# A change to a kernel

A Trainium2 kernel in raw Bass. Each change is traced through the code before it is run; then its result is given, and at the end why.

## The inputs

From the reference program:

~~~python
D_MODEL = 2048
BATCH = 1
SEQ = 256
DEPTH = 1
DEC_BATCH = 8
DEC_SEQ = 1
PAST_LEN = 1024
PAGE_SIZE = 128
M_HEADS = 4
M_DK = 256
M_DV = 256
M_CHUNK = 64
A_HEADS = 16
A_KV_HEADS = 4
A_HEAD_DIM = 64
A_GROUP = A_HEADS // A_KV_HEADS
WINDOW = 128
A_BLOCK = WINDOW
M_QK_W = M_HEADS * M_DK
M_V_W = M_HEADS * M_DV
A_Q_W = A_HEADS * A_HEAD_DIM
A_KV_W = A_KV_HEADS * A_HEAD_DIM
SPLIT_SIZES = (M_QK_W, M_QK_W, M_V_W, M_V_W, M_HEADS, M_HEADS, A_Q_W, A_KV_W, A_KV_W)
IN_COLS = 2 * M_QK_W + 2 * M_V_W + 2 * M_HEADS + A_Q_W + 2 * A_KV_W
MIX_WIDTH = M_V_W + A_Q_W
N_GROUPS = 4
EXPERTS_PER_GROUP = 8
N_EXPERTS = N_GROUPS * EXPERTS_PER_GROUP
TOP_K = 2
D_EXPERT = 512
MOE_BLOCK = 128
PLE_DIM = 256
EPS = 1e-6
kernel_name = 'hymba_mlstm_swa_hmoe_step'
_drawn_inputs = setup_inputs
def setup_inputs(seed: int = 0) -> dict:
    key = jax.random.key(seed)
    ks = jax.random.split(key, 32)
    f32 = jnp.float32
    def nrm(k, shape, scale):
        return jax.random.normal(k, shape, f32) * scale
    D = D_MODEL
    return {
        'x_prompt': nrm(ks[0], (BATCH, SEQ, D), 1.0),
        'x_sample': nrm(ks[1], (DEC_BATCH, DEC_SEQ, D), 1.0),
        'p_prompt': nrm(ks[2], (DEPTH, BATCH, SEQ, PLE_DIM), 1.0),
        'p_sample': nrm(ks[3], (DEPTH, DEC_BATCH, DEC_SEQ, PLE_DIM), 1.0),
        'state_mlstm_C': nrm(ks[4], (DEPTH, DEC_BATCH, M_HEADS, M_DV, M_DK), 0.1),
        'state_mlstm_n': nrm(ks[5], (DEPTH, DEC_BATCH, M_HEADS, M_DK), 0.5),
        'state_mlstm_m': nrm(ks[6], (DEPTH, DEC_BATCH, M_HEADS), 1.0),
        'state_swa_k': nrm(ks[7], (DEPTH, DEC_BATCH, WINDOW, A_KV_HEADS, A_HEAD_DIM), 1.0),
        'state_swa_v': nrm(ks[8], (DEPTH, DEC_BATCH, WINDOW, A_KV_HEADS, A_HEAD_DIM), 1.0),
        'g_mix': 1.0 + nrm(ks[9], (DEPTH, D), 0.05),
        'w_in': nrm(ks[10], (DEPTH, D, IN_COLS), D ** -0.5),
        'b_igate': nrm(ks[11], (DEPTH, M_HEADS), 0.1),
        'b_fgate': 3.0 + 3.0 * jax.random.uniform(ks[12], (DEPTH, M_HEADS), f32),
        'g_mh': 1.0 + nrm(ks[13], (DEPTH, M_V_W), 0.05),
        'attn_sinks': nrm(ks[14], (DEPTH, A_HEADS), 0.5),
        'w_out': nrm(ks[15], (DEPTH, MIX_WIDTH, D), MIX_WIDTH ** -0.5),
        'g_ffn': 1.0 + nrm(ks[16], (DEPTH, D), 0.05),
        'w_router_g': nrm(ks[17], (DEPTH, D, N_GROUPS), D ** -0.5),
        'b_router_g': nrm(ks[18], (DEPTH, N_GROUPS), 0.01),
        'w_router_e': nrm(ks[19], (DEPTH, D, N_EXPERTS), D ** -0.5),
        'b_router_e': nrm(ks[20], (DEPTH, N_EXPERTS), 0.01),
        'w_gate': nrm(ks[21], (DEPTH, N_EXPERTS, D, D_EXPERT), D ** -0.5),
        'w_up': nrm(ks[22], (DEPTH, N_EXPERTS, D, D_EXPERT), D ** -0.5),
        'w_down': nrm(ks[23], (DEPTH, N_EXPERTS, D_EXPERT, D), D_EXPERT ** -0.5),
        'g_ple': 1.0 + nrm(ks[24], (DEPTH, D), 0.05),
        'w_ple_gate': nrm(ks[25], (DEPTH, D, D), D ** -0.5),
        'w_ple_proj': nrm(ks[26], (DEPTH, PLE_DIM, D), PLE_DIM ** -0.5),
        'g_final': 1.0 + nrm(ks[27], (D,), 0.05),
    }
def setup_inputs(seed=0):
    import zlib
    import numpy as np
    out = dict(_drawn_inputs(seed))
    spreads = {}
    factors = {'attn_sinks': 4.213, 'b_router_g': 3.329, 'b_router_e': 3.255, 'g_ple': 6.6}
    for name, (base, spread) in spreads.items():
        noise = np.random.default_rng([zlib.crc32(name.encode()), seed]).standard_normal(out[name].shape)
        drawn = base * np.exp(spread * noise) if base else spread * noise
        out[name] = __import__('jax').numpy.asarray(drawn.astype(out[name].dtype))
    for name, factor in factors.items():
        out[name] = (out[name] * factor).astype(out[name].dtype)
    return out
~~~

## The kernel

This version passes the check below. Parts that the changes do not touch are left out, as marked.

~~~python
from collections import namedtuple
from contextlib import ExitStack
import numpy as np
import concourse.bass as bass
from concourse import mybir
F32 = mybir.dt.float32
F32R = mybir.dt.float32r
I32 = mybir.dt.int32
ALU = mybir.AluOpType
ACT = mybir.ActivationFunctionType
AX = mybir.AxisListType.X
P = 128
D = 2048
KD = D // P
SEQ, NS = 256, 8
NT = SEQ + NS
TILES = ((0, P), (P, P), (SEQ, NS))
MH, DK = 4, 256
AH, KV, HD = 16, 4, 64
# ... lines 20 to 23 left out
EPS = 1e-6
A_GROUPS = 3
X_GROUPS = 6
O_GROUPS = 4
GW = 512
CK = 4
NCH = KD // CK
SLOTS = 32
PASSES = -(-NT // SLOTS)
RAW = 6
LEAD = 6
SPL = 3
EK = 8
# ... lines 37 to 42 stand in the diff
MQ0, MK0, MV0, MO0 = 12, 20, 28, 36
NPT = 44
C_MQ, C_GATES, C_AQ = 0, 4096, 4104
GROUP_TILES = (AQ0, AQ0 + 4, AK0, MK0, MK0 + 4, MV0, MV0 + 4, MQ0, MQ0 + 4, MO0, MO0 + 4)
Group = namedtuple("Group", "weights col k0 k1 banks")
class Counted:
    def __init__(self, sem):
        self.sem, self.n = sem, 0
    def inc(self, ins, by=1):
        ins.then_inc(self.sem, by)
        self.n += by
        return self.n
def chain(engine, counted):
    def link(ins):
        engine.wait_ge(counted.sem, counted.inc(ins))
    return link
class Core:
    def __init__(self, nc, ctx, groups):
        self.nc, self.ctx = nc, ctx
        self.ps = ctx.enter_context(nc.psum_tensor("ps", [P, 8, 512], F32))
        self.act_chain = Counted(self.sem("act_chain"))
        self.dve_chain = Counted(self.sem("dve_chain"))
        self.pool_chain = Counted(self.sem("pool_chain"))
        self.raw_landed = [self.sem(f"raw_landed{i}") for i in range(NCH)]
        self.raw_free = self.sem("raw_free")
        self.proj_done = self.sem("proj_done")
        self.copied = {"A": self.sem("proj_copied_act"), "V": self.sem("proj_copied_dve")}
        self.groups = groups
# ... lines 71 to 75 left out
        self.scale_ready = self.sem("scale_ready")
        self.turned, self.added = self.sem("turned"), self.sem("added")
        self.turned_banks = 0
        self.norm_sems = [self.sem(f"norm_{n}") for n in
                          "ss_clear squares mean root rows turned stored copied0 copied1".split()]
    def sem(self, name, ctx=None):
        return (ctx or self.ctx).enter_context(self.nc.semaphore(name))
    def sb(self, name, shape, dt=F32, ctx=None):
        return (ctx or self.ctx).enter_context(self.nc.sbuf_tensor(name, shape, dt))
def weight_group(w, col):
    return w.rearrange("(k p) c -> p k c", p=P)[:, :, col]
def load_chunk(core, sp, q):
    g, c, _ = core.chunks[q]
    G = core.groups[g]
    if q >= NCH:
        used, _, last = core.chunks[q - NCH]
        if last:
            sp.wait_ge(core.proj_done, 4 * (used + 1))
        else:
            sp.wait_ge(core.raw_free, sum(not x[2] for x in core.chunks[:q - NCH + 1]))
    k = G.k0 + c * CK
    src = weight_group(G.weights, slice(G.col, G.col + GW))[:, k:k + CK, :]
    sp.dma_start(core.raw[:, q % NCH, :].rearrange("p (k c) -> p k c", k=CK), src).then_inc(core.raw_landed[q % NCH], 16)
def wait_copied(core, engine, g, j):
    own = core.groups[g].banks[j]
    n = sum(x == own for G in core.groups[:g] for x in G.banks)
    engine.wait_ge(core.copied[own], n + sum(x == own for x in core.groups[g].banks[:j + 1]))
def project_chunk(core, pe, xT, q):
    nc, ps = core.nc, core.ps
    g, c, last = core.chunks[q]
    pe.wait_ge(core.raw_landed[q % NCH], 16 * (q // NCH + 1))
# ... lines 107 to 110 left out
    if c == 0 or last:
        for j in range(4):
            if c == 0 and g:
                wait_copied(core, pe, g - 1, j)
            for k in range(CK):
                ins = tile(j, k)
            if last:
                ins.then_inc(core.proj_done, 1)
    else:
        for k in range(CK):
            for j in range(4):
                ins = tile(j, k)
    if not last:
        ins.then_inc(core.raw_free, 1)
def bank_done(core, engine, g, j):
    engine.wait_ge(core.proj_done, 4 * g + j + 1)
def act_banks(core, act, g, dst, func=ACT.Copy):
    for j in range(4):
        if core.groups[g].banks[j] == "A":
            bank_done(core, act, g, j)
            core.nc.scalar.activation(dst(j), core.ps[:, j, 0:NT], func).then_inc(core.copied["A"], 1)
def dve_banks(core, dve, g, dst):
    for j in range(4):
# ... lines 134 to 184 stand in the diff
    u = core.norm_runs
    core.norm_runs += 1
    ss_clear, squares, mean_ready, root_ready, rows_ready, turned, stored = core.norm_sems[:7]
    copied = core.norm_sems[7:9]
    scale_ready = core.scale_ready
    def take(engine, k):
        engine.wait_ge(turned, u * KD + k + 1)
        src, dst = ps[:, k % 8, 0:NT], xT[:, k, :]
        if k % 2 == 0:
            scale = gain_cols[:, k:k + 1] if gain_cols is not None else 1.0
            nc.scalar.activation(dst, src, ACT.Copy, scale=scale).then_inc(copied[0], 1)
        elif gain_cols is not None:
            nc.vector.tensor_scalar(dst, src, gain_cols[:, k:k + 1], None, ALU.mult).then_inc(copied[1], 1)
        else:
            nc.vector.tensor_copy(dst, src).then_inc(copied[1], 1)
    with nc.Block() as block:
        @block.scalar
        def _(act):
            sum_squares(core, act, xn, ss, u)
            if gain_row is None:
                t, n = 2, TILES[2][1]
                act.wait_ge(scale_ready, core.scaled_runs + 1)
                nc.scalar.activation(xn[0:n, t, :], core.x_res[0:n, t, :], ACT.Copy, scale=ss[0:n, t:t + 1]
                                     ).then_inc(rows_ready, 1)
            for k in range(0, KD, 2):
                take(act, k)
        @block.vector
        def _(dve):
            link = chain(dve, core.dve_chain)
            inverse_root(core, dve, link, xn, ss, u)
            if gain_row is None:
                dve.sem_inc(scale_ready, 1)
# ... lines 217 to 230 left out
        def _(pe):
            pe.wait_ge(rows_ready, u * 3 + 3)
            for k in range(KD):
                if k >= 8:
                    pe.wait_ge(copied[k % 2], u * (KD // 2) + (k - 8) // 2 + 1)
                for t, (t0, n) in enumerate(TILES):
                    last = nc.tensor.transpose(ps[:, k % 8, t0:t0 + n], xn[0:n, t, k * P:(k + 1) * P],
                                               core.ident[0:n, 0:n])
                last.then_inc(turned, 1)
        if rows_out is not None:
            @block.sync
            def _(sp):
                sp.wait_ge(rows_ready, u * 3 + 3)
                for t, (t0, n) in enumerate(TILES):
                    sp.dma_start(rows_out[t0:t0 + n, :], xn[0:n, t, :]).then_inc(stored, 16)
                sp.wait_ge(stored, 48)
    if gain_row is None:
        core.scaled_runs += 1
def sum_squares(core, act, scratch, ss, u):
    ss_clear, squares, mean_ready, root_ready = core.norm_sems[:4]
    act.wait_ge(ss_clear, u + 1)
    for t in (0, 2):
        n = TILES[t][1]
        core.nc.scalar.activation(scratch[0:n, t, :], core.x_res[0:n, t, :], ACT.Square,
                                  accum_out=ss[0:n, t:t + 1]).then_inc(squares, 1)
    act.wait_ge(mean_ready, u + 1)
    core.nc.scalar.activation(ss[:], ss[:], ACT.Sqrt).then_inc(root_ready, 1)
def inverse_root(core, dve, link, scratch, ss, u):
    nc = core.nc
    ss_clear, squares, mean_ready, root_ready = core.norm_sems[:4]
    link(nc.vector.memset(ss[:], 1.0))
    dve.sem_inc(ss_clear, 1)
    x = core.x_res[:, 1, :]
    link(nc.vector.tensor_tensor_reduce(scratch[:, 1, :], x, x, 1.0, 0.0, ALU.mult, ALU.add, ss[:, 1:2]))
    dve.wait_ge(squares, u * 2 + 2)
# ... lines 266 to 275 stand in the diff
    t1, t2 = S("t1", [MH, NT]), S("t2", [MH, NT])
    fsum, amax = S("fsum", [MH, SEQ]), S("amax", [MH, SEQ])
    arow = S("arow", [MH, 3, SEQ])
    causal = S("causal", [P, 256])
# ... lines 280 to 300 stand in the diff
            load_chunk(core, sp, NCH)
            sp.wait_ge(q["m_arow"], 1)
            sp.dma_start(core.amax_rows, amax[:]).then_inc(q["m_amax"], 16)
            sp.wait_ge(q["m_amax"], 16)
            sp.dma_start(amax_wide[:].rearrange("p h t -> p (h t)"),
                         core.amax_rows.rearrange("(o h) t -> o (h t)", o=1).to_broadcast([P, MH * SEQ])
# ... lines 307 to 322 stand in the diff
                    c = (kind * 2 + b) * MH
# ... lines 324 to 339 stand in the diff
            nc.scalar.activation(t2[:], t2[:], ACT.Ln, bias=1.0).then_inc(q["m_lf2"], 1)
            act.wait_ge(q["m_arow"], 2)
            nc.scalar.activation(arow[:, 2, :], arow[:, 2, :], ACT.Exp).then_inc(q["m_en"], 1)
            act.wait_ge(q["m_cols"], 1)
            nc.scalar.activation(col[:, 0, :], cols[:, 1].rearrange("p b h -> p (b h)"), ACT.Exp).then_inc(q["m_en"], 1)
            act.wait_ge(q["m_sg1"], 1)
            nc.scalar.activation(sg[:, 6:9, :], sg[:, 6:9, :], ACT.Exp).then_inc(q["m_sg2"], 1)
            for h in range(MH):
                act.wait_ge(q["m_e1"], h + 1)
# ... lines 349 to 363 stand in the diff
            dve.wait_ge(q["m_lf2"], 2)
            link(V.scalar_tensor_tensor(lf[:], t1[:], 0.0, t2[:], ALU.max, ALU.add))
            link(V.tensor_scalar(lf[:], lf[:], -1.0, None, ALU.mult))
            link(V.tensor_scalar(t1[:], gates[:, 0, :], bi[:], None, ALU.add))
            link(V.tensor_tensor_scan(fsum[:], core.ones[0:MH, 0:1].to_broadcast([MH, SEQ]), lf[:, 0:SEQ], 0.0, ALU.mult, ALU.add))
            link(V.tensor_tensor(arow[:, 0, :], t1[:, 0:SEQ], fsum[:], ALU.subtract))
            V.tensor_tensor_scan(amax[:], arow[:, 0, :], arow[:, 0, :], 0.0, ALU.max, ALU.max).then_inc(q["m_arow"], 1)
            dve.wait_ge(q["m_arow"], 1)
            link(V.tensor_copy(mend[:, 0:1], amax[:, SEQ - 1:SEQ]))
            V.tensor_scalar(arow[:, 2, :], arow[:, 0, :], mend[:, 0:1], None, ALU.subtract).then_inc(q["m_arow"], 1)
            link(V.scalar_tensor_tensor(arow[:, 1, :], fsum[:], -1.0, amax[:], ALU.mult, ALU.subtract))
            link(V.tensor_tensor(mend[:, 1:2], mend[:, 0:1], fsum[:, SEQ - 1:SEQ], ALU.add))
            dve.wait_ge(q["m_en"], 1)
            V.tensor_scalar(arow[:, 2, :], arow[:, 2, :], DK ** -0.5, None, ALU.mult).then_inc(q["m_arow"], 1)
# ... lines 378 to 384 stand in the diff
            link(V.tensor_tensor(sg[:, 6, :], sg[:, 0, :], sg[:, 4, :], ALU.subtract))
            link(V.tensor_tensor(sg[:, 7, :], sg[:, 3, :], sg[:, 4, :], ALU.subtract))
            V.tensor_scalar(sg[:, 8, :], sg[:, 5, :], -1.0, None, ALU.mult).then_inc(q["m_sg1"], 1)
            dve.wait_ge(q["m_sg2"], 1)
            link(V.tensor_scalar(sg[:, 7, :], sg[:, 7, :], DK ** -0.5, None, ALU.mult))
            eye = core.ident[0:NS, 0:NS].rearrange("p (b o) -> p b o", o=1).to_broadcast([NS, NS, MH])
            for i, row in enumerate((6, 7)):
# ... lines 392 to 397 stand in the diff
                link(V.scalar_tensor_tensor(et[:, h, 0:256], amax_wide[:, h, :], -1.0, causal[:], ALU.mult, ALU.add))
# ... lines 399 to 406 stand in the diff
    S = lambda name, shape, dt=F32: core.sb(name, shape, dt, ctx)
    kswp = S("kswp", [P, 2, NT])
    avtok = S("avtok", [P, 2, 256])
    aktok = S("aktok", [P, 256])
    new_kv = S("new_kv", [NS, 2, 256])
    mask = S("mask", [P, 256])
    sinks = S("sinks", [P, AH])
# ... lines 414 to 420 left out
    first, after = core.first_chunk[A_GROUPS], core.first_chunk[A_GROUPS + X_GROUPS]
# ... lines 422 to 427 left out
             "s_pT s_pv a_bias s_straight").split()
    q = {n: core.sem(n, ctx) for n in names}
    core.spent = range(min(x.num for x in q.values()), max(x.num for x in q.values()) + 1)
    def span(b):
        return 128 * (b + 1)
    with nc.Block() as block:
# ... lines 434 to 439 stand in the diff
            link(nc.gpsimd.affine_select(out=mask[:], in_=mask[:], compare_op=ALU.is_gt, fill=-BIG,
                                         base=0, pattern=[[1, 256]], channel_multiplier=-1))
            link(nc.gpsimd.memset(spread[:], 0.0))
            link(nc.gpsimd.affine_select(out=spread[:].rearrange("p (b h) -> p b h", b=NS),
                                         in_=spread[:].rearrange("p (b h) -> p b h", b=NS),
                                         compare_op=ALU.not_equal, fill=1.0, base=0,
                                         pattern=[[0, NS], [1, AH]], channel_multiplier=-1))
            pool.sem_inc(q["a_const"], 1)
# ... lines 448 to 469 left out
        def _(pe):
# ... lines 471 to 494 left out
            def turn(u):
                b = u % 2
                pe.wait_ge(q["a_prob"], u + 1)
                if u >= 1:
                    pe.wait_ge(q["a_mixed"], u)
                for i in range(4):
                    for kb in range(b + 1):
                        n = i * 2 + kb
                        last = nc.tensor.transpose(ps[:, 6 + n // 4, (n % 4) * P:(n % 4 + 1) * P],
                                                   sm[:, u % 2, i, kb * P:(kb + 1) * P], core.ident[:])
                last.then_inc(q["a_turn"], 1)
            def values(u):
                g, b = divmod(u, 2)
                pe.wait_ge(q["a_turned"], u + 1)
                for i in range(4):
                    lo = (i % 2) * HD
                    for kb in range(b + 1):
                        last = nc.tensor.matmul(ps[lo:lo + HD, 6, (i // 2) * P:(i // 2 + 1) * P],
                                                avtok[:, kb, g * HD:(g + 1) * HD], prT[:, i * 2 + kb, :],
                                                start=(kb == 0), stop=(kb == b))
                last.then_inc(q["a_pv"], 1)
# ... lines 516 to 562 left out
        def _(act):
# ... lines 564 to 600 left out
            nc.scalar.activation(sT[:].rearrange("p (c a) -> p a c", a=2), ps[:, 4:6, 0:P // 2], ACT.Copy,
                                 scale=HD ** -0.5).then_inc(q["s_sT"], 1)
# ... lines 603 to 665 left out
    src = w["state_mlstm_C"][0, b].rearrange("h (v p) k -> p (h v) k", p=P)
    sp.dma_start(cst[:, b % C_SLOTS, :].rearrange("p (t k) -> p t k", k=DK), src).then_inc(core.state_landed[b % C_SLOTS], 16)
def mlstm(core, w, out, hT, pT, mixT, m, ctx):
    nc, ps = core.nc, core.ps
    S = lambda name, shape, dt=F32: core.sb(name, shape, dt, ctx)
# ... lines 671 to 680 left out
    diag = S("den_diag", [NS, NS, MH])
    vd = S("vd", [P, 8, NS])
    num = S("num", [P, 8, NS])
# ... lines 684 to 686 left out
    et, cols, col, sg, tab, mend, cst = m["et"], m["cols"], m["col"], m["sg"], m["tab"], m["mend"], m["cst"]
# ... lines 688 to 692 left out
    first, after = core.first_chunk[first_group], core.first_chunk[first_group + 2 + O_GROUPS]
# ... lines 694 to 696 left out
    with nc.Block() as block:
# ... lines 698 to 767 left out
        def _(pe):
            def turn(n):
                tile, off, t = jobs[n]
                t0, rows = TILES[t]
                if n >= 4:
                    pe.wait_ge(q["m_rows"], n - 3)
                for i in range(4):
                    last = nc.tensor.transpose(ps[0:rows, 4 + n % 4, i * P:(i + 1) * P],
                                               pT[:, tile + off + i, t0:t0 + rows], core.ident[:])
                last.then_inc(q["m_rowsT"], 1)
# ... lines 778 to 788 left out
            def values(h):
                pe.wait_ge(q["m_wt"], h + 1)
                if h >= 1:
                    pe.wait_ge(q["m_den"], 2 * h)
                for t in range(2):
                    for s in range(t + 1):
                        lhs = et[:, h, t * P:(t + 1) * P] if s == 0 else et[:, h, 256:384]
                        last = nc.tensor.matmul(ps[:, 6 + t, 0:DK + 1], lhs, vaug[:, s, h, :],
                                                start=(s == 0), stop=(s == t))
                last.then_inc(q["m_num"], 1)
# ... lines 799 to 880 left out
        def _(act):
# ... lines 882 to 933 left out
            nc.scalar.activation(vd[:, 0:4, :], ps[:, 4, 480:512].rearrange("p (h b) -> p h b", h=MH), ACT.Sqrt,
                                 scale=1.0 / DK, bias=core.eps[:]).then_inc(q["m_root"], 1)
            partial(3)
        @block.vector
        def _(dve):
# ... lines 939 to 1050 left out
            V.tensor_tensor(nsq[:], num[:], num[:], ALU.mult).then_inc(q["m_sqs"], 1)
# ... lines 1052 to 1059 left out
def out_project(core, w, part, mixT, oT):
    nc, ps = core.nc, core.ps
    first_group = A_GROUPS + X_GROUPS + 2 + O_GROUPS
    with nc.Block() as block:
        @block.sync
        def _(sp):
            for t, (t0, n) in enumerate(TILES):
                src = w["x_prompt"][0, t0:t0 + n, :] if t < 2 else w["x_sample"].rearrange("b s d -> (b s) d")
                sp.dma_start(core.x_res[0:n, t, :], src).then_inc(core.x_landed, 16)
            sp.dma_start(core.gain_row[:], w["g_ffn"].to_broadcast([P, D])).then_inc(core.gain_landed, 16)
            first = core.first_chunk[first_group]
            for q in range(first + NCH, first + O_GROUPS * 2):
                load_chunk(core, sp, q)
        @block.tensor
        def _(pe):
            project_and_turn(core, pe, mixT, oT, first_group, lambda g: wait_copied(core, pe, first_group + g, 3))
        @block.vector
# ... lines 1077 to 1083 stand in the diff
                    bank_done(core, dve, first_group + g, j)
                    nc.vector.tensor_tensor(oT[:, 4 * g + j, :], ps[:, j, 0:NT], part[:, 4 * g + j, :], ALU.add
                                            ).then_inc(core.copied["V"], 1)
            add_turned(core, dve, 3)
    core.turned_banks += 12
def project_and_turn(core, pe, xT, oT, first_group, wait_ready):
    nc, ps = core.nc, core.ps
    def turn(g):
        wait_ready(g)
        for t, (t0, rows) in enumerate(TILES):
            n = 3 * g + t
            if n >= 4:
                pe.wait_ge(core.added, core.turned_banks + n - 3)
            for i in range(4):
                last = nc.tensor.transpose(ps[0:rows, 4 + n % 4, i * P:(i + 1) * P], oT[:, 4 * g + i, t0:t0 + rows],
                                           core.ident[:])
            last.then_inc(core.turned, 1)
# ... lines 1101 to 1107 left out
def add_turned(core, dve, g):
    nc, ps = core.nc, core.ps
    for t, (_, rows) in enumerate(TILES):
# ... lines 1111 to 1113 left out
        nc.vector.tensor_tensor(x, x, ps[0:rows, 4 + n % 4, :], ALU.add).then_inc(core.added, 1)
# ... lines 1115 to 1118 left out
def ring_slot(core, at):
    half = ECH // 2
    part = core.raw[:, 2 * at:2 * at + 2, :] if at < half else core.more[:, 2 * (at - half):2 * (at - half) + 2, :]
    return part.rearrange("p a c -> p (a c)")
def router(core, w, xT, rt, ctx):
    nc, ps = core.nc, core.ps
    S = lambda name, shape, dt=F32: core.sb(name, shape, dt, ctx)
# ... lines 1126 to 1137 left out
    with nc.Block() as block:
        @block.gpsimd
        def _(pool):
# ... lines 1141 to 1144 left out
            link(nc.gpsimd.affine_select(out=valid[:, 2:3], in_=valid[:, 2:3], compare_op=ALU.is_gt, fill=0.0,
                                         base=NS, pattern=[[0, 1]], channel_multiplier=-1))
# ... lines 1147 to 1154 left out
        def _(sp):
            sp.dma_start(wr[:, :, 0:NG], w["w_router_g"][0].rearrange("(k p) c -> p k c", p=P)).then_inc(q["r_loaded"], 16)
            sp.dma_start(wr[:, :, NG:NL], w["w_router_e"][0].rearrange("(k p) c -> p k c", p=P)).then_inc(q["r_loaded"], 16)
            sp.dma_start(br[:, 0:NG], w["b_router_g"]).then_inc(q["r_loaded"], 16)
            sp.dma_start(br[:, NG:NL], w["b_router_e"]).then_inc(q["r_loaded"], 16)
            for t, (t0, n) in enumerate(TILES):
                src = w["p_prompt"][0, 0, t0:t0 + n, :] if t < 2 else w["p_sample"][0].rearrange("b s d -> (b s) d")
                sp.dma_start(core.pin[0:n, t, :], src).then_inc(core.ple_loaded, 16)
            sp.dma_start(core.wp[:], w["w_ple_proj"][0].rearrange("(k p) c -> p k c", p=P)).then_inc(core.ple_loaded, 16)
            for at in range(ECH):
                src, dst = expert_chunk(core, w, at // EI, at % EI, 0, at)
                sp.dma_start(dst, src).then_inc(core.expert_landed[at], 16)
# ... lines 1167 to 1187 left out
        def _(act):
            act.wait_ge(q["p_turned"], 1)
            act.wait_ge(q["r_const"], 1)
            nc.scalar.activation(core.pinT[:, :, 0:NT], ps[:, 6:8, 0:NT], ACT.Copy)
            act.wait_ge(q["r_in1"], 1)
            nc.scalar.activation(a[:], a[:], ACT.Exp).then_inc(q["r_exp1"], 1)
            act.wait_ge(q["r_in2"], 1)
            nc.scalar.activation(c[:, 5, :], c[:, 5, :], ACT.Exp).then_inc(q["r_exp2"], 1)
# ... lines 1196 to 1240 left out
def experts(core, w, rt, rows, ydram, ctx):
    nc, ps = core.nc, core.ps
    S = lambda name, shape, dt=F32: core.sb(name, shape, dt, ctx)
# ... lines 1244 to 1269 left out
    with nc.Block() as block:
        @block.gpsimd
        def _(pool):
            link = chain(pool, core.pool_chain)
            link(nc.gpsimd.memset(xe[:], 0.0))
            for a in range(4):
                own = slice(a * SLOTS, (a + 1) * SLOTS)
# ... lines 1277 to 1286 left out
        def _(dve):
            link = chain(dve, core.dve_chain)
            link(nc.vector.tensor_copy(flag[:], rt["need"][0:1, :]))
        @block.tensor
        def _(pe):
            pe.sem_inc(q["chunk_used"], ECH)
            pe.sem_inc(q["x_turned"], 1)
            pe.sem_inc(q["hot_used"], 1)
# ... lines 1295 to 1495 left out
def tail_stage(core, w, rt, ydram, out_p, out_s, ctx):
    nc, ps = core.nc, core.ps
    S = lambda name, shape, dt=F32: core.sb(name, shape, dt, ctx)
# ... lines 1499 to 1520 left out
    with nc.Block() as block:
        @block.gpsimd
        def _(pool):
            link = chain(pool, core.pool_chain)
            link(nc.gpsimd.memset(ss[:], 0.0))
            link(nc.gpsimd.memset(fs[:], 0.0))
            link(nc.gpsimd.memset(gain_s[:], 0.0))
            pool.sem_inc(q["t_gain"], 1)
# ... lines 1529 to 1580 left out
        def _(pe):
            def turn(m):
                kind, part = early[m]
                pe.wait_ge(q["x_added"], m + 1)
                if m == 6:
                    pe.wait_ge(q["xsT_copied"], 1)
                elif m >= 2:
                    pe.wait_ge(q["xT_copied"], m - 1 - (m > 6))
                for k in range(4):
                    src = xs[:, k * P:(k + 1) * P] if kind == SMP else core.x_res[:, tile[kind], (part * 4 + k) * P:(part * 4 + k + 1) * P]
                    last = nc.tensor.transpose(ps[:, 6 + m % 2, k * P:(k + 1) * P], src, core.ident[:])
                last.then_inc(q["xT_turned"], 1)
# ... lines 1593 to 1653 left out
        def _(act):
            def take(m):
# ... lines 1656 to 1658 left out
                for k in range(4):
                    kk = 4 * part + k
                    ins = nc.scalar.activation(xT[:, kk, t * P:(t + 1) * P], ps[:, 6 + m % 2, k * P:(k + 1) * P], ACT.Copy,
                                               scale=core.gcols[:, 40 + kk:41 + kk])
                ins.then_inc(q["xT_copied"], 1)
            def square(m):
# ... lines 1665 to 1683 left out
            squares = len(early)
            order = [(g, kind) for g in range(4) for kind in (T0, SMP, T1)]
            for n, (g, kind) in enumerate(order):
# ... lines 1687 to 1703 left out
                if g == 3:
                    root(froots[:, kind:kind + 1], 4 + (T0, SMP, T1).index(kind))
                    if kind != SMP:
                        act.wait_ge(q["t_ready"], 4 + (T0, SMP, T1).index(kind))
                        half = y[tile[kind]][:, 0:D // 2]
                        nc.scalar.activation(half, half, ACT.Copy, scale=froots[:, kind:kind + 1]).then_inc(q["y_scaled"], 1)
        @block.vector
        def _(dve):
            link = chain(dve, core.dve_chain)
            V = nc.vector
            def add(m):
# ... lines 1715 to 1718 left out
                else:
                    t = tile[kind]
                    dve.wait_ge(q[f"t_landed{t}{part}"], 16)
                    own = slice(part * GW, (part + 1) * GW)
# ... lines 1723 to 1745 left out
            for n, (g, kind) in enumerate(order):
                dve.wait_ge(q["gate_ready"], n + 1)
                if kind == SMP:
                    own = slice(g * P, (g + 1) * P)
                    o, p, x, gain, dst = gate[:, kind, 0:P], pps[:, own], xs[:, own], gain_s[:, own], ys[:, own]
                else:
                    t, own = tile[kind], slice(g * GW, (g + 1) * GW)
                    o, p, x, gain, dst = gate[:, kind, :], pp[:, t, own], core.x_res[:, t, own], gain_row[:, own], y[t][:, own]
                link(V.tensor_tensor(o, o, p, ALU.mult))
                V.tensor_tensor(x, x, o, ALU.add).then_inc(q["x_updated"], 1)
# ... lines 1756 to 1769 left out
                dve.wait_ge(q["t_ready"], 4 + i)
                dve.wait_ge(q["y_weighted"], n + 1)
                scaled = ys if kind == SMP else y[tile[kind]][:, D // 2:D]
                V.tensor_scalar(scaled, scaled, one, None, ALU.mult).then_inc(q["y_scaled"], 1)
def projection_groups(w):
    def groups(weights, cols, k0, k1, banks):
        return [Group(weights, c, k0, k1, banks) for c in cols]
# ... lines 1777 to 1783 stand in the diff
    with ExitStack() as ctx:
        core = Core(nc, ctx, projection_groups(w))
        core.raw = core.sb("raw", [P, RAW, 2048])
# ... lines 1787 to 1795 stand in the diff
        core.amax_rows = nc.dram_tensor("amax_rows", (MH, SEQ), F32, kind="Internal").ap()
        core.kq_rows = nc.dram_tensor("kq_rows", (NS, 2 * MH * DK), F32, kind="Internal").ap()
        core.ident, core.ones = core.sb("ident", [P, P]), core.sb("ones", [P, P])
        core.upper, core.gcols = core.sb("upper", [P, P]), core.sb("gcols", [P, 56])
        core.eps, core.grows = core.sb("eps", [P, 1]), core.sb("grows", [56, P])
        with ExitStack() as mix:
            S = lambda name, shape: core.sb(name, shape, F32, mix)
            hT, mixT, pT = S("hT", [P, KD, NT]), S("mixT", [P, KD, NT]), S("pT", [P, NPT, NT])
            m = {"cols": S("cols", [P, 3, 2, MH]), "col": S("col", [P, 6, 8]), "sg": S("sg", [NS, 10, MH]),
                 "tab": S("tab", [P, 3, NS, MH]), "mend": S("mend", [MH, 2]), "cst": core.x_res,
# ... lines 1806 to 1816 stand in the diff
                mlstm(core, w, out, hT, pT, mixT, m, s)
            with ExitStack() as s:
                oT = core.sb("oT", [P, KD, NT], F32, s)
                out_project(core, w, hT, mixT, oT)
        core.expert_landed = [core.sem(f"expert_landed{i}") for i in range(ECH)]
        rt = {"slot": core.sb("slot", [P, SLOTS], F32), "ids": core.sb("ids", [P, 3, NE, 2], F32),
              "level": core.sb("level", [P, PASSES], F32), "wt": core.sb("wt_tok", [P, 2, 3], F32),
              "rank": core.sb("rank", [P, 3, NE], F32), "need": core.sb("need", [P, PASSES], F32)}
        core.pin, core.wp = core.sb("pin", [P, 3, PLE]), core.sb("wp", [P, 2, D])
        core.pinT = core.sb("pinT", [P, 2, SEQ + SLOTS])
        core.ple_loaded = core.sem("ple_inputs_loaded")
        core.more = core.sb("more", [P, RAW, 2048])
        core.tail = {"xs": core.gain_row[:, 0:GW], "ybs": core.gain_row[:, GW:3 * GW].rearrange("p (i c) -> p i c", i=2),
                     "pps": core.gain_row[:, 3 * GW:4 * GW], "pp": core.more[:, 0:2, :],
                     "yb": core.more[:, 2:6, :].rearrange("p (t i) d -> p t i d", i=2),
                     "wts": core.sb("wts", [P, 2]), "same": core.sb("same", [P, P]), "xs_landed": core.sem("xs_landed")}
        with ExitStack() as s:
            xn = core.sb("xn2", [P, 3, D], F32, s)
# ... lines 1835 to 1862 left out
~~~

## The check

Each version is built for the chip and then run in the instruction-level simulator with its race detector on. The run must end, and the outputs must be finite and agree with the reference within bounds. A version can fail by a data race, a semaphore race, a deadlock, NaN or inf, wrong values, a read of memory that it has not written, or a refusal by the build. The simulator fills memory that was never written with NaN and refuses most reads of bytes that still belong to an earlier tile.

## Change 1, to the kernel above

~~~diff
--- before.py
+++ after.py
@@ -37,6 +37,7 @@
 EI = 2
 ECH = 3 * EI
 C_SLOTS = 3
+WARM = 14
 NONE = 4096.0
 BIG = 1.0e30
 AQ0, AK0, AV0 = 0, 8, 10
@@ -134,51 +135,6 @@
         if core.groups[g].banks[j] == "V":
             bank_done(core, dve, g, j)
             core.nc.vector.tensor_copy(dst(j), core.ps[:, j, 0:NT]).then_inc(core.copied["V"], 1)
-def constants(core, w):
-    nc = core.nc
-    core.consts_ready = core.sem("consts_ready")
-    core.grows_landed = core.sem("grows_landed")
-    with nc.Block() as block:
-        @block.gpsimd
-        def _(pool):
-            link = chain(pool, core.pool_chain)
-            link(nc.gpsimd.memset(core.wg8[:], 0.0))
-            link(nc.gpsimd.memset(core.ident[:], 0.0))
-            link(nc.gpsimd.memset(core.ones[:], 1.0))
-            link(nc.gpsimd.memset(core.eps[:], EPS))
-            link(nc.gpsimd.affine_select(out=core.ident[:], in_=core.ident[:], compare_op=ALU.not_equal,
-                                         fill=1.0, base=0, pattern=[[-1, P]], channel_multiplier=1))
-            link(nc.gpsimd.affine_select(out=core.upper[:], in_=core.ones[:], compare_op=ALU.is_gt,
-                                         fill=0.0, base=0, pattern=[[1, P]], channel_multiplier=-1))
-            pool.sem_inc(core.consts_ready, 1)
-        @block.sync
-        def _(sp):
-            for t, (t0, n) in enumerate(TILES):
-                src = w["x_prompt"][0, t0:t0 + n, :] if t < 2 else w["x_sample"].rearrange("b s d -> (b s) d")
-                sp.dma_start(core.x_res[0:n, t, :], src).then_inc(core.x_landed, 16)
-            at = 0
-            for name, n in (("g_mix", 16), ("g_mh", 8), ("g_ffn", 16), ("g_ple", 16)):
-                sp.dma_start(core.grows[at:at + n, :], w[name].rearrange("l (k p) -> (l k) p", p=P)
-                             ).then_inc(core.grows_landed, 16)
-                at += n
-            sp.wait_ge(core.consts_ready, 1)
-            for b in range(2):
-                c = C_GATES + b * MH
-                sp.dma_start(core.wg8[:, :, 32 * b:32 * b + MH],
-                             w["w_in"][0].rearrange("(k p) c -> p k c", p=P)[:, :, c:c + MH]).then_inc(core.gates_landed, 16)
-            for q in range(NCH):
-                load_chunk(core, sp, q)
-            sp.wait_ge(core.x_landed, 48)
-        @block.vector
-        def _(dve):
-            dve.wait_ge(core.gcols_turned, 1)
-            nc.vector.tensor_copy(core.gcols[:], core.ps[:, 0, 0:56])
-        @block.tensor
-        def _(pe):
-            pe.wait_ge(core.consts_ready, 1)
-            pe.wait_ge(core.grows_landed, 64)
-            nc.tensor.transpose(core.ps[:, 0, 0:56], core.grows[:], core.ident[0:56, 0:56]
-                                ).then_inc(core.gcols_turned, 1)
 def norm_stage(core, xn, xT, ctx, gain_cols=None, gain_row=None, rows_out=None):
     nc, ps = core.nc, core.ps
     ss = core.sb(f"norm{core.norm_runs}_ss", [P, 3], F32, ctx)
@@ -266,10 +222,15 @@
     nc.vector.tensor_scalar(ss[:], ss[:], 1.0 / D, EPS, ALU.mult, ALU.add).then_inc(mean_ready, 1)
     dve.wait_ge(root_ready, u + 1)
     link(nc.vector.reciprocal(ss[:], ss[:]))
-def mix_project(core, w, hT, pT, m, ctx):
+def mix_project(core, w, hT, mixT, pT, m, ctx):
     nc, ps = core.nc, core.ps
     S = lambda name, shape, dt=F32: core.sb(name, shape, dt, ctx)
     wg8 = core.wg8
+    raw_h = mixT
+    wg = S("wg", [P, KD, 2 * MH])
+    warm = S("warm", [P, 256])
+    squares = S("norm_squares", [P, D])
+    r, r_rows, r_wide = S("norm_r", [P, 3]), S("norm_r_rows", [P, 3, P]), S("norm_r_wide", [P, NT])
     gates = S("gates", [MH, 2, NT])
     bi, bf = S("bi", [MH, 1]), S("bf", [MH, 1])
     lf = S("lf", [MH, NT])
@@ -280,21 +241,44 @@
     amax_wide = S("amax_wide", [P, MH, SEQ])
     diag = S("diag", [NS, 2, NS, MH])
     et, cols, col, sg, tab, mend = m["et"], m["cols"], m["col"], m["sg"], m["tab"], m["mend"]
-    names = ("gates_done m_small m_causal m_lf1 m_lf2 m_arow m_en m_colsT m_cols m_sT m_sg1 m_sg2 m_diag m_tabT "
+    names = ("n_consts n_zero n_warm n_x0 n_x1 n_grows n_gcolsT n_gcols n_wg n_turned n_copied_act n_copied_dve n_squares n_square1 "
+             "n_mean n_root n_rows n_wideT n_wide n_scaled gates_done m_small m_causal m_lf1 m_lf2 m_arow m_en m_colsT m_cols m_sT m_sg1 m_sg2 m_diag m_tabT "
              "m_amax m_e1 m_e2").split()
-    q = {n: core.sem(n) for n in names}
-    core.gates_small = q["m_small"]
+    q = {n: core.sem(n, ctx) for n in names}
+    core.first_spent = range(min(x.num for x in q.values()), max(x.num for x in q.values()) + 1)
     first, after = 0, core.first_chunk[A_GROUPS]
     with nc.Block() as block:
         @block.gpsimd
         def _(pool):
             link = chain(pool, core.pool_chain)
+            nc.gpsimd.memset(warm[:], 1.0).then_inc(q["n_warm"], 1)
+            link(nc.gpsimd.memset(core.ident[:], 0.0))
+            link(nc.gpsimd.affine_select(out=core.ident[:], in_=core.ident[:], compare_op=ALU.not_equal,
+                                         fill=1.0, base=0, pattern=[[-1, P]], channel_multiplier=1))
+            link(nc.gpsimd.memset(r[:], 1.0))
+            pool.sem_inc(q["n_consts"], 1)
+            link(nc.gpsimd.memset(wg8[:], 0.0))
+            link(nc.gpsimd.memset(core.ones[:], 1.0))
+            link(nc.gpsimd.memset(core.eps[:], EPS))
+            pool.wait_ge(q["n_wg"], 16)
+            for b in range(2):
+                link(nc.gpsimd.tensor_copy(wg8[:, :, 32 * b:32 * b + MH], wg[:, :, b * MH:(b + 1) * MH]))
+            pool.sem_inc(q["n_zero"], 1)
+            link(nc.gpsimd.affine_select(out=core.upper[:], in_=core.ones[:], compare_op=ALU.is_gt,
+                                         fill=0.0, base=0, pattern=[[1, P]], channel_multiplier=-1))
             link(nc.gpsimd.memset(causal[:], 0.0))
             link(nc.gpsimd.affine_select(out=causal[:], in_=causal[:], compare_op=ALU.is_ge, fill=-BIG,
                                          base=0, pattern=[[1, 256]], channel_multiplier=-1))
             pool.sem_inc(q["m_causal"], 1)
         @block.sync
         def _(sp):
+            for half in range(2):
+                own = slice(half * (D // 2), (half + 1) * (D // 2))
+                for t, (t0, n) in enumerate(TILES):
+                    src = w["x_prompt"][0, t0:t0 + n, own] if t < 2 else w["x_sample"].rearrange("b s d -> (b s) d")[:, own]
+                    sp.dma_start(core.x_res[0:n, t, own], src).then_inc(q[f"n_x{half}"], 16)
+            for n in range(NCH):
+                load_chunk(core, sp, n)
             sp.dma_start(bi[:], w["b_igate"].rearrange("l h -> h l")).then_inc(q["m_small"], 16)
             sp.dma_start(bf[:], w["b_fgate"].rearrange("l h -> h l")).then_inc(q["m_small"], 16)
             sp.dma_start(sg[:, 0, :], w["state_mlstm_m"][0]).then_inc(q["m_small"], 16)
@@ -307,16 +291,51 @@
                          ).then_inc(q["m_amax"], 16)
             for n in range(NCH + 1, after + NCH):
                 load_chunk(core, sp, n)
+                if n == NCH + 1:
+                    sp.wait_ge(q["n_squares"], 1)
+                    sp.wait_ge(q["n_square1"], 1)
+                    sp.wait_ge(q["gates_done"], 1)
                 if n - NCH - 1 < C_SLOTS:
                     load_state(core, sp, w, m["cst"], n - NCH - 1)
         @block.tensor
         def _(pe):
-            pe.wait_ge(core.gates_landed, 32)
-            for k in range(KD):
-                last = nc.tensor.matmul(ps[0:32 + MH, 4, 0:NT], wg8[:, k, :], hT[:, k, :],
+            def turn(k):
+                if k == KD // 2:
+                    pe.wait_ge(q["n_x1"], 48)
+                if k == 6:
+                    pe.wait_ge(q["n_gcols"], 1)
+                if k >= 6:
+                    pe.wait_ge(q[("n_copied_act", "n_copied_dve")[k % 2]], (k - 6) // 2 + 1)
+                for t, (t0, n) in enumerate(TILES):
+                    last = nc.tensor.transpose(ps[:, k % 6, t0:t0 + n], core.x_res[0:n, t, k * P:(k + 1) * P],
+                                               core.ident[0:n, 0:n])
+                last.then_inc(q["n_turned"], 1)
+            def gate_columns(k):
+                pe.wait_ge(q[("n_copied_act", "n_copied_dve")[k % 2]], k // 2 + 1)
+                return nc.tensor.matmul(ps[0:32 + MH, 6, 0:NT], wg8[:, k, :], raw_h[:, k, :],
                                         start=(k == 0), stop=(k == KD - 1))
+            pe.wait_ge(q["n_warm"], 1)
+            for n in range(WARM):
+                nc.tensor.matmul(ps[:, 7, 0:256], warm[:, 0:P], warm[:], start=True, stop=True)
+            pe.wait_ge(q["n_consts"], 1)
+            pe.wait_ge(q["n_grows"], 64)
+            nc.tensor.transpose(ps[:, 7, 0:56], core.grows[:], core.ident[0:56, 0:56]).then_inc(q["n_gcolsT"], 1)
+            pe.wait_ge(q["n_x0"], 48)
+            for k in range(4):
+                turn(k)
+            pe.wait_ge(q["n_zero"], 1)
+            for k in range(4, KD):
+                turn(k)
+                gate_columns(k - 4)
+            for k in range(KD - 4, KD):
+                last = gate_columns(k)
             last.then_inc(q["gates_done"], 1)
-            project_chunk(core, pe, hT, 0)
+            project_chunk(core, pe, raw_h, 0)
+            pe.wait_ge(q["n_rows"], 1)
+            for t, (t0, n) in enumerate(TILES):
+                last = nc.tensor.matmul(ps[:, 7, t0:t0 + n], r_rows[0:n, t, :], core.ident[0:n, 0:n], start=True, stop=True)
+            last.then_inc(q["n_wideT"], 1)
+            project_chunk(core, pe, raw_h, 1)
             pe.wait_ge(q["m_arow"], 3)
             for kind in range(3):
                 for b in range(2):
@@ -324,16 +343,39 @@
                     last = nc.tensor.transpose(ps[:, 5, c:c + MH], arow[:, kind, b * P:(b + 1) * P],
                                                core.ident[0:MH, 0:MH])
             last.then_inc(q["m_colsT"], 1)
-            nc.tensor.transpose(ps[0:NS, 6, 0:MH], t1[:, SEQ:NT], core.ident[0:MH, 0:MH])
-            nc.tensor.transpose(ps[0:NS, 6, MH:2 * MH], lf[:, SEQ:NT], core.ident[0:MH, 0:MH]).then_inc(q["m_sT"], 1)
-            project_chunk(core, pe, hT, 1)
+            nc.tensor.transpose(ps[0:NS, 7, 0:MH], t1[:, SEQ:NT], core.ident[0:MH, 0:MH])
+            nc.tensor.transpose(ps[0:NS, 7, MH:2 * MH], lf[:, SEQ:NT], core.ident[0:MH, 0:MH]).then_inc(q["m_sT"], 1)
+            project_chunk(core, pe, raw_h, 2)
             pe.wait_ge(q["m_diag"], 1)
-            nc.tensor.matmul(ps[:, 7, 0:64], core.ones[0:NS, :], diag[:].rearrange("p a b h -> p (a b h)"),
+            nc.tensor.matmul(ps[:, 6, 0:64], core.ones[0:NS, :], diag[:].rearrange("p a b h -> p (a b h)"),
                              start=True, stop=True).then_inc(q["m_tabT"], 1)
-            for n in range(2, after):
+            project_chunk(core, pe, raw_h, 3)
+            for n in range(NCH, after):
+                if n == NCH:
+                    pe.wait_ge(q["n_scaled"], KD)
                 project_chunk(core, pe, hT, n)
         @block.scalar
         def _(act):
+            at = 0
+            for name, n in (("g_mix", 16), ("g_mh", 8), ("g_ffn", 16), ("g_ple", 16)):
+                act.dma_start(core.grows[at:at + n, :], w[name].rearrange("l (k p) -> (l k) p", p=P)).then_inc(q["n_grows"], 16)
+                at += n
+            act.dma_start(wg[:], w["w_in"][0].rearrange("(k p) c -> p k c", p=P)[:, :, C_GATES:C_GATES + 2 * MH]
+                          ).then_inc(q["n_wg"], 16)
+            act.wait_ge(q["n_gcols"], 1)
+            for k in range(0, KD, 2):
+                act.wait_ge(q["n_turned"], k + 1)
+                nc.scalar.activation(raw_h[:, k, :], ps[:, k % 6, 0:NT], ACT.Copy, scale=core.gcols[:, k:k + 1]
+                                     ).then_inc(q["n_copied_act"], 1)
+            for t in (0, 2):
+                n = TILES[t][1]
+                square = nc.scalar.activation(squares[0:n, :], core.x_res[0:n, t, :], ACT.Square, accum_out=r[0:n, t:t + 1])
+                if t == 0:
+                    chain(act, core.act_chain)(square)
+                else:
+                    square.then_inc(q["n_squares"], 1)
+            act.wait_ge(q["n_mean"], 1)
+            nc.scalar.activation(r[:], r[:], ACT.Sqrt).then_inc(q["n_root"], 1)
             act.wait_ge(q["m_lf1"], 1)
             nc.scalar.activation(t2[:], t2[:], ACT.Exp, scale=-1.0).then_inc(q["m_lf2"], 1)
             act.wait_ge(q["m_lf2"], 1)
@@ -349,15 +391,40 @@
                 for s in range(2):
                     o = et[:, h, 0:256] if s == 0 else et[:, h, 256:384]
                     nc.scalar.activation(o, o, ACT.Exp, bias=cols[:, 0, s, h:h + 1]).then_inc(q["m_e2"], 1)
-            for g in range(A_GROUPS):
+            for g in range(1, A_GROUPS):
                 act_banks(core, act, g, lambda j: pT[:, GROUP_TILES[g] + j, :])
         @block.vector
         def _(dve):
             link = chain(dve, core.dve_chain)
             V = nc.vector
+            dve.wait_ge(q["n_gcolsT"], 1)
+            V.tensor_copy(core.gcols[:], ps[:, 7, 0:56]).then_inc(q["n_gcols"], 1)
+            dve.wait_ge(q["n_gcols"], 1)
+            for k in range(1, KD, 2):
+                dve.wait_ge(q["n_turned"], k + 1)
+                V.tensor_scalar(raw_h[:, k, :], ps[:, k % 6, 0:NT], core.gcols[:, k:k + 1], None, ALU.mult
+                                ).then_inc(q["n_copied_dve"], 1)
+            x = core.x_res[:, 1, :]
+            link(V.tensor_tensor_reduce(amax_wide[:].rearrange("p h t -> p (h t)"), x[:, 0:D // 2], x[:, 0:D // 2], 1.0, 0.0,
+                                        ALU.mult, ALU.add, r[:, 1:2]))
+            link(V.tensor_tensor_reduce(amax_wide[:].rearrange("p h t -> p (h t)"), x[:, D // 2:D], x[:, D // 2:D], 1.0, 0.0,
+                                        ALU.mult, ALU.add, r_wide[:, 0:1]))
+            V.tensor_tensor(r[:, 1:2], r[:, 1:2], r_wide[:, 0:1], ALU.add).then_inc(q["n_square1"], 1)
+            dve.wait_ge(q["n_square1"], 1)
+            dve.wait_ge(q["n_squares"], 1)
+            V.tensor_scalar(r[:], r[:], 1.0 / D, EPS, ALU.mult, ALU.add).then_inc(q["n_mean"], 1)
+            dve.wait_ge(q["n_root"], 1)
+            link(V.reciprocal(r[:], r[:]))
+            dve.wait_ge(q["n_zero"], 1)
+            for t in range(3):
+                ins = V.tensor_scalar(r_rows[:, t, :], core.ones[:], r[:, t:t + 1], None, ALU.mult)
+            ins.then_inc(q["n_rows"], 1)
+            dve.wait_ge(q["n_wideT"], 1)
+            link(V.tensor_copy(r_wide[:], ps[:, 7, 0:NT]))
             dve.wait_ge(q["gates_done"], 1)
             for b in range(2):
-                link(V.tensor_copy(gates[:, b, :], ps[32 * b:32 * b + MH, 4, 0:NT]))
+                own = slice(32 * b, 32 * b + MH)
+                link(V.tensor_tensor(gates[:, b, :], ps[own, 6, 0:NT], r_wide[own, :], ALU.mult))
             dve.wait_ge(q["m_small"], 48)
             link(V.tensor_scalar(t1[:], gates[:, 1, :], bf[:], -1.0, ALU.add, ALU.mult))
             V.scalar_tensor_tensor(t2[:], t1[:], -1.0, t1[:], ALU.mult, ALU.max).then_inc(q["m_lf1"], 1)
@@ -378,7 +445,7 @@
             dve.wait_ge(q["m_colsT"], 1)
             V.tensor_copy(cols[:].rearrange("p a b h -> p (a b h)"), ps[:, 5, 0:24]).then_inc(q["m_cols"], 1)
             dve.wait_ge(q["m_sT"], 1)
-            link(V.tensor_copy(sg[:, 1:3, :], ps[0:NS, 6, 0:8].rearrange("p (a h) -> p a h", a=2)))
+            link(V.tensor_copy(sg[:, 1:3, :], ps[0:NS, 7, 0:8].rearrange("p (a h) -> p a h", a=2)))
             link(V.tensor_tensor(sg[:, 3, :], sg[:, 1, :], sg[:, 2, :], ALU.subtract))
             link(V.tensor_tensor(sg[:, 4, :], sg[:, 0, :], sg[:, 3, :], ALU.max))
             link(V.tensor_tensor(sg[:, 5, :], sg[:, 2, :], sg[:, 4, :], ALU.add))
@@ -392,6 +459,8 @@
                 link(V.tensor_tensor(diag[:, i], eye, sg[:, row, :].rearrange("p (o h) -> p o h", o=1).to_broadcast([NS, NS, MH]),
                                      ALU.mult))
             dve.sem_inc(q["m_diag"], 1)
+            for k in range(KD):
+                V.tensor_tensor(hT[:, k, :], raw_h[:, k, :], r_wide[:], ALU.mult).then_inc(q["n_scaled"], 1)
             dve.wait_ge(q["m_causal"], 1)
             dve.wait_ge(q["m_amax"], 32)
             for h in range(MH):
@@ -399,8 +468,11 @@
                 V.scalar_tensor_tensor(et[:, h, 256:384], amax_wide[:, h, P:256], -1.0, causal[:, 0:P],
                                        ALU.mult, ALU.add).then_inc(q["m_e1"], 1)
             dve.wait_ge(q["m_tabT"], 1)
-            link(V.tensor_copy(tab[:, 0:2].rearrange("p a b h -> p (a b h)"), ps[:, 7, 0:64]))
-            for g in range(A_GROUPS):
+            link(V.tensor_copy(tab[:, 0:2].rearrange("p a b h -> p (a b h)"), ps[:, 6, 0:64]))
+            for j in range(4):
+                bank_done(core, dve, 0, j)
+                V.tensor_tensor(pT[:, GROUP_TILES[0] + j, :], ps[:, j, 0:NT], r_wide[:], ALU.mult).then_inc(core.copied["V"], 1)
+            for g in range(1, A_GROUPS):
                 dve_banks(core, dve, g, lambda j: pT[:, GROUP_TILES[g] + j, :])
 def attention(core, w, out, hT, pT, mixT, ctx):
     nc, ps = core.nc, core.ps
@@ -434,6 +506,7 @@
         @block.gpsimd
         def _(pool):
             link = chain(pool, core.pool_chain)
+            pool.sem_clear(core.first_spent)
             link(nc.gpsimd.memset(mask[:], 0.0))
             link(nc.gpsimd.affine_select(out=mask[:], in_=mask[:], compare_op=ALU.is_ge, fill=-BIG,
                                          base=P, pattern=[[-1, 256]], channel_multiplier=1))
@@ -1077,7 +1150,7 @@
         def _(dve):
             for g in range(4):
                 if g == 1:
-                    dve.wait_ge(core.x_landed, 96)
+                    dve.wait_ge(core.x_landed, 48)
                 if g:
                     add_turned(core, dve, g - 1)
                 for j in range(4):
@@ -1777,7 +1850,7 @@
     wi, wo = w["w_in"][0], w["w_out"][0]
     four = [g * GW for g in range(O_GROUPS)]
     tiles = [(t - MQ0) * P + C_MQ for t in GROUP_TILES[A_GROUPS:]]
-    return (groups(wi, [C_AQ + g * GW for g in range(A_GROUPS)], 0, KD, "AAVV")
+    return (groups(wi, [C_AQ], 0, KD, "VVVV") + groups(wi, [C_AQ + g * GW for g in range(1, A_GROUPS)], 0, KD, "AAVV")
             + groups(wi, tiles[:X_GROUPS], 0, KD, "AAVV") + groups(wi, tiles[X_GROUPS:], 0, KD, "AAAA")
             + groups(wo, four, KD // 2, KD, "AAAA") + groups(wo, four, 0, KD // 2, "VVVV"))
 def build(nc, w, out):
@@ -1787,9 +1860,7 @@
         core.x_res = core.sb("x_res", [P, 3, D])
         core.gain_row = core.sb("gain_row", [P, D])
         core.x_landed = core.sem("x_landed")
-        core.gates_landed = core.sem("gates_landed")
         core.gain_landed = core.sem("gain_landed")
-        core.gcols_turned = core.sem("gcols_turned")
         core.state_landed = [core.sem(f"state_landed{i}") for i in range(C_SLOTS)]
         rows = nc.dram_tensor("ffn_rows", (NT, D), F32, kind="Internal").ap()
         ydram = nc.dram_tensor("expert_rows", (2 * NT, D), F32, kind="Internal").ap()
@@ -1806,11 +1877,7 @@
                  "et": core.gain_row[:, 0:MH * 384].rearrange("p (h c) -> p h c", h=MH)}
             with ExitStack() as s:
                 core.wg8 = core.sb("wg8", [P, KD, 32 + MH], F32, s)
-                constants(core, w)
-                with ExitStack() as s2:
-                    xn = core.sb("xn", [P, 3, D], F32, s2)
-                    norm_stage(core, xn, hT, s2, gain_cols=core.gcols[:, 0:16])
-                mix_project(core, w, hT, pT, m, s)
+                mix_project(core, w, hT, mixT, pT, m, s)
             with ExitStack() as s:
                 attention(core, w, out, hT, pT, mixT, s)
             with ExitStack() as s:
~~~

### Trace

1. The hunks in order.
   - `WARM = 14` is added.
   - `constants` is removed, and with it `consts_ready`, `grows_landed`, `gates_landed`, `gcols_turned` and 48 counts of `x_landed`.
   - `mix_project` gains `mixT` (as `raw_h`), `wg`, `warm`, `squares`, `r`, `r_rows`, `r_wide` and twenty `n_*` semaphores. All its semaphores move to the stage's `ctx`, with `core.first_spent`; `gates_small` goes.
   - Pool builds the constants, and copies `wg` into `wg8`.
   - SP loads `x_res` in halves, loads four chunks, and guards `load_state`.
   - PE warms on bank 7, turns `x_res` into banks 0-5, sums gates in bank 6, and widens `r` in bank 7. `m_sT` moves to bank 7 and `m_tabT` to bank 6.
   - ACT issues five DMAs, copies even `k`, squares tiles 0 and 2, and drops group 0.
   - DVE copies odd `k`, forms `r`, `r_wide` and scaled gates, writes `hT`, and drains group 0 with scaling.
   - Attention clears `first_spent`; `x_landed` 96 becomes 48; group 0's banks become "VVVV"; the first `norm_stage` call goes.

2. Constants and gains. Does each engine see the constants before use? Pool links the `ident` memset, the select and the `r` memset before `pool.sem_inc(q["n_consts"], 1)`, and PE waits for it and for `n_grows` 64, four DMAs of 16. The transpose raises `n_gcolsT`; DVE copies bank 7 into `gcols` and raises `n_gcols`, for which ACT and DVE both wait. So the `r` memset also precedes every write of `r`, through `n_consts`, `n_gcolsT` and `n_gcols`. `warm` has its own `n_warm`. `wg8` is zeroed, then filled after `n_wg` 16 by linked copies, then `n_zero`; PE takes `n_zero` before any gate matmul. DVE takes it before reading `ones`.

3. Turn loop. Is a bank overwritten before it was read? k=0: bank 0, no wait. k=6: bank 0 again, `(6-6)//2+1` = 1 on `n_copied_act`, the copy of k=0. k=9: bank 3, DVE count 2, the copy of k=3. k=15: bank 3, DVE count 5, the copy of k=9. Parity survives a step of 6, so the right semaphore is used. The second half of `x_res` begins at column 1024, which is k=8, and `if k == KD // 2` waits for `n_x1` 48 there.

4. Can the interleave lock? At k=4 PE turns 4, then `gate_columns(0)` waits for ACT's first copy, which needs `n_turned` 1 and `n_gcols`, both already due. At k=15 it needs the copy of 11, whose turn is past. The tail 12..15 waits for counts 7, 7, 8, 8. Every awaited copy follows an issued turn, so there is no cycle.

5. Banks 0-3 for chunk 0. Turns 12..15 used them. `gate_columns(14)` and `(15)` waited for both copiers to reach 8, and `project_chunk(core, pe, raw_h, 0)` comes after. The gate group owns bank 6 alone, so no other `start` clears its bits.

6. The norm. ACT squares tile 0 with a chain wait, then tile 2 raising `n_squares`; the chain wait also guards the shared `squares` scratch. DVE reduces two halves of tile 1 into `r[:, 1:2]` and `r_wide[:, 0:1]`, linked, then adds and raises `n_square1`. Scratch is [P, 1024] in `amax_wide`, 4*256 elements, equal to the input. SP's later DMA into `amax_wide` follows `m_arow` 1, which is later on DVE than those links. Mean waits for both squares, `Sqrt` waits for `n_mean`, and the reciprocal waits for `n_root`. Rows 8..127 of column 2 keep 1.0, so no NaN arises.

7. Widening. `r_rows[0:n, t, :]` is [n, 128] with a row's constant `r`; against `ident[0:n, 0:n]` the product at [m, c] is `r[c]` on all 128 partitions. Three `start=True` matmuls write disjoint columns of bank 7. The Trainium skill's PSUM page says `first_mm` clears bits, not data, so the earlier columns stay. The `n_rows` increment sits on the third `tensor_scalar` only; VectorE's queue is strict FIFO by the TensorE page, and the increment is attached to the last engine instruction. DVE copies `r_wide` after `n_wideT`.

8. Gates. `V.tensor_tensor(gates[:, b, :], ps[own, 6, 0:NT], r_wide[own, :], ALU.mult)` has one PSUM and one SBUF input, both at partition 0 or both at 32. The VectorE rule allows one PSUM tensor input, and the different-quadrant hang needs two SBUF inputs. Bank 6 is next written by `m_tabT` after `m_diag`, later on DVE. Bank 7's next write follows `m_arow` 3, after the `r_wide` copy. Both close.

9. Scaling. Groups 0's four chunks use `raw_h`; DVE multiplies each drained bank by `r_wide`. Chunks from 4 on use `hT`, which is `raw_h * r_wide`, after `n_scaled` 16. Since gain is per input row and `r` per token, both equal the old normalised product. DVE's reads of ACT's half of `raw_h` are ordered by `gates_done`, which followed ACT count 8.

10. Does PE's wait for `n_scaled` lock with DVE? PE gives `m_colsT` and `m_sT`, runs chunk 2, waits for `m_diag`, gives `m_tabT`, runs chunk 3, then waits. DVE reaches the `hT` loop right after `m_diag`. Then DVE waits for `m_amax` 32. SP gives that after `load_chunk(NCH)`, needing `raw_free` 1 from chunk 0, and `m_arow` 1. DVE then finds `m_tabT` and `proj_done` 1..4 met. Chunk 4 waits for copies V 1..4, supplied by those drains. ACT's group 1 comes after `m_e1`, which DVE gives before draining group 0. No cycle.

11. Counts after "VVVV". `wait_copied` and the load waits are computed from `groups`, so new A and V totals follow. Group count stays 1+2 = 3.

12. State loads into `cst`, which is `x_res`. At n=5 SP waits for `n_squares`, `n_square1` and `gates_done`; the last covers all transposes, the others all square reads. All three `load_state` calls come after. `x_landed` now gets only `out_project`'s 48, and its wait is 48.

13. Clearing. Are increments of `first_spent` possibly late? Every DMA semaphore is awaited in full: `n_x0`, `n_x1`, `n_grows`, `n_wg`, `m_small` 48, `m_amax` 32. The clear is in the next block. Might attention's own semaphores take the released numbers and be cleared under use? That depends on the order in which released numbers are handed out. The existing `core.spent` scheme releases attention's semaphores the same way; its clearing lines are left out. This is the one point the printed lines cannot settle.

14. Space. Named buffers: `raw` 49152, `x_res` 24576, `gain_row` 8192, `hT`/`mixT` 33792, `pT` 46464, constants and small tables about 3100, `wg8` 2304, stage about 28100. That is near 196 KB decimal against about 212,800 bytes, about 17 KB clear of what is printed.

15. Second norm. `norm_runs` is now 0 there, and its waits for squares, mean, root, rows, turns and copies scale with `u`, while `stored` 48 counts this run's own three stores, so its fresh semaphores agree. Uses of removed names in left-out lines cannot be seen.

16. Weighing. No fault was found in the traced orders, banks, values or lifetimes. The riskiest new access is the state DMA over `x_res`, closed by `sp.wait_ge(q["gates_done"], 1)` with the two square waits. The remaining doubt is the reuse of semaphore numbers in step 13. The forecast is a pass.

Verdict before the run: it passes the check (chance of passing: 80 in 100).

### Result

The version passed the check. It also gave the right result on a Trainium2 chip.

## Why change 1 passed

A near version failed with a semaphore race:

~~~text
SemaphoreRace: DVE (I-557) increments semaphore 140:n_squares from 2 to 3 and is not ordered after Activation (I-499)'s wait for it >= 1, which can be met by Activation (I-497) (incremented it to 1) and also by this update: on hardware the wait may pass after either.
~~~

From that version to this one:

~~~diff
--- before.py
+++ after.py
@@ -242,5 +242,5 @@
     diag = S("diag", [NS, 2, NS, MH])
     et, cols, col, sg, tab, mend = m["et"], m["cols"], m["col"], m["sg"], m["tab"], m["mend"]
-    names = ("n_consts n_zero n_warm n_x0 n_x1 n_grows n_gcolsT n_gcols n_wg n_turned n_copied_act n_copied_dve n_squares "
+    names = ("n_consts n_zero n_warm n_x0 n_x1 n_grows n_gcolsT n_gcols n_wg n_turned n_copied_act n_copied_dve n_squares n_square1 "
              "n_mean n_root n_rows n_wideT n_wide n_scaled gates_done m_small m_causal m_lf1 m_lf2 m_arow m_en m_colsT m_cols m_sT m_sg1 m_sg2 m_diag m_tabT "
              "m_amax m_e1 m_e2").split()
@@ -293,5 +293,6 @@
                 load_chunk(core, sp, n)
                 if n == NCH + 1:
-                    sp.wait_ge(q["n_squares"], 3)
+                    sp.wait_ge(q["n_squares"], 1)
+                    sp.wait_ge(q["n_square1"], 1)
                     sp.wait_ge(q["gates_done"], 1)
                 if n - NCH - 1 < C_SLOTS:
@@ -369,8 +370,9 @@
             for t in (0, 2):
                 n = TILES[t][1]
-                if t:
-                    act.wait_ge(q["n_squares"], 1)
-                nc.scalar.activation(squares[0:n, :], core.x_res[0:n, t, :], ACT.Square, accum_out=r[0:n, t:t + 1]
-                                     ).then_inc(q["n_squares"], 1)
+                square = nc.scalar.activation(squares[0:n, :], core.x_res[0:n, t, :], ACT.Square, accum_out=r[0:n, t:t + 1])
+                if t == 0:
+                    chain(act, core.act_chain)(square)
+                else:
+                    square.then_inc(q["n_squares"], 1)
             act.wait_ge(q["n_mean"], 1)
             nc.scalar.activation(r[:], r[:], ACT.Sqrt).then_inc(q["n_root"], 1)
@@ -404,12 +406,11 @@
                                 ).then_inc(q["n_copied_dve"], 1)
             x = core.x_res[:, 1, :]
-            V.tensor_tensor_reduce(amax_wide[:].rearrange("p h t -> p (h t)"), x[:, 0:D // 2], x[:, 0:D // 2], 1.0, 0.0,
-                                   ALU.mult, ALU.add, r[:, 1:2]).then_inc(core.dve_chain.sem, 1)
-            core.dve_chain.n += 1
-            dve.wait_ge(core.dve_chain.sem, core.dve_chain.n)
+            link(V.tensor_tensor_reduce(amax_wide[:].rearrange("p h t -> p (h t)"), x[:, 0:D // 2], x[:, 0:D // 2], 1.0, 0.0,
+                                        ALU.mult, ALU.add, r[:, 1:2]))
             link(V.tensor_tensor_reduce(amax_wide[:].rearrange("p h t -> p (h t)"), x[:, D // 2:D], x[:, D // 2:D], 1.0, 0.0,
                                         ALU.mult, ALU.add, r_wide[:, 0:1]))
-            V.tensor_tensor(r[:, 1:2], r[:, 1:2], r_wide[:, 0:1], ALU.add).then_inc(q["n_squares"], 1)
-            dve.wait_ge(q["n_squares"], 3)
+            V.tensor_tensor(r[:, 1:2], r[:, 1:2], r_wide[:, 0:1], ALU.add).then_inc(q["n_square1"], 1)
+            dve.wait_ge(q["n_square1"], 1)
+            dve.wait_ge(q["n_squares"], 1)
             V.tensor_scalar(r[:], r[:], 1.0 / D, EPS, ALU.mult, ALU.add).then_inc(q["n_mean"], 1)
             dve.wait_ge(q["n_root"], 1)
~~~

The delicate place is the sum of squares. ACT squares tiles 0 and 2, DVE squares tile 1, and several engines wait on the results.

The rule comes from the message: a wait meant for one increment must not also be satisfiable by another increment that is ordered neither after the wait nor after the increment it is meant for. In the near version ACT's two squares and DVE's add all raised `n_squares`, and ACT waited for `>= 1` between its squares. The message pairs that wait, I-499, with DVE's I-557. Nothing orders DVE's add after ACT's wait or after I-497, so DVE could have supplied the 1 that was meant to come from I-497. ACT might then reuse the `squares` scratch before tile 0's square had finished.

Here each semaphore of the squares is raised by one engine. Tile 0's square uses `chain(act, core.act_chain)(square)`, a semaphore used by ACT alone in the printed lines. Only tile 2's square raises `n_squares`, once, and it is issued after that chain wait, so 1 means both ACT squares are done. DVE's add raises `n_square1`.

SP and DVE wait for both. This keeps the mean complete, and together with `sp.wait_ge(q["gates_done"], 1)` keeps `load_state` off `x_res` until its squares and transposes have read it.

The trace in hindsight. The forecast was right. Steps 6 and 12 decided it: the ACT chain wait, the wait for both squares, and the guard before the state loads. The trace did not ask whether another engine's increment could meet a square wait, which is the fault the near version had; its facts nevertheless contain the answer. Step 13's "the one point the printed lines cannot settle" is too narrow, since step 15 names another. The recounted bank waits, gate counts and space total agree.

The pass settles, for this build, the doubt of step 13 about reused semaphore numbers and the clear of `first_spent`. It also settles step 15's doubt about removed names in left-out lines. Step 15's start of `norm_runs` rests on a left-out line.

To carry over. When a reduction is split between two engines, list every increment that can meet each wait; if one engine waits on an intermediate count while the other raises the same semaphore unordered, use a semaphore per engine.
